# A change to a kernel

A Trainium2 kernel in raw Bass. Each change is traced through the code before it is run; then its result is given, and at the end why.

## The inputs

From the reference program:

~~~python
D_MODEL = 1024
BATCH = 1
SEQ = 512
DEPTH = 1
HEAD_DIM = 64
BRANCH_WIDTH = 8 * HEAD_DIM
RWKV_HEADS = BRANCH_WIDTH // HEAD_DIM
RWKV_WIDTH = BRANCH_WIDTH
RWKV_W_LORA = 64
RWKV_A_LORA = 64
RWKV_G_LORA = 128
RWKV_LN_EPS = 64e-5
NSA_HEADS = BRANCH_WIDTH // HEAD_DIM
NSA_KV_GROUPS = 2
NSA_WIDTH = BRANCH_WIDTH
NSA_KV_WIDTH = NSA_KV_GROUPS * HEAD_DIM
CMP_STRIDE = 16
CMP_LEN = 2 * CMP_STRIDE
CMP_HIDDEN = 256
SEL_BLOCK = 64
SEL_TOPK = 16
SEL_OVERLAP_W = (1.0, 2.0, 2.0, 2.0, 1.0)
SEL_FORCE_SCORE = 1e4
NSA_WINDOW = 512
Q_BLOCK = 128
SWA_HEADS = BRANCH_WIDTH // HEAD_DIM
SWA_KV_HEADS = 2
SWA_WIDTH = BRANCH_WIDTH
SWA_KV_WIDTH = SWA_KV_HEADS * HEAD_DIM
SWA_WINDOW = 128
REL_BUCKETS = 32
REL_MAX_DIST = 1024
FFN_HIDDEN = ((8 * D_MODEL + 3 * 256 - 1) // (3 * 256)) * 256
N_BRANCHES = 3
NORM_EPS = 1e-6
NEG_INF = -1e30
RWKV_COLS = 3 * RWKV_WIDTH + RWKV_W_LORA + RWKV_A_LORA + RWKV_G_LORA
NSA_COLS = NSA_WIDTH + 6 * NSA_KV_WIDTH + 3 * NSA_HEADS
~~~

The reference program's inputs, by name, type and shape:

~~~text
x: float32 [1, 512, 1024]
norm_pre_mix: float32 [1, 1024]
norm_post_mix: float32 [1, 1024]
norm_pre_ffn: float32 [1, 1024]
norm_post_ffn: float32 [1, 1024]
w_in: float32 [1, 1024, 6936]
rwkv_mu: float32 [1, 1792]
rwkv_w0: float32 [1, 512]
rwkv_w2: float32 [1, 64, 512]
rwkv_a0: float32 [1, 512]
rwkv_a2: float32 [1, 64, 512]
rwkv_g2: float32 [1, 128, 512]
rwkv_k_k: float32 [1, 512]
rwkv_k_a: float32 [1, 512]
rwkv_r_k: float32 [1, 8, 64]
rwkv_ln_w: float32 [1, 512]
rwkv_ln_b: float32 [1, 512]
nsa_pe_k: float32 [1, 32, 64]
nsa_pe_v: float32 [1, 32, 64]
nsa_ck_w1: float32 [1, 2048, 256]
nsa_ck_w2: float32 [1, 256, 64]
nsa_cv_w1: float32 [1, 2048, 256]
nsa_cv_w2: float32 [1, 256, 64]
swa_sinks: float32 [1, 8]
rel_bias: float32 [32, 16]
w_branch: float32 [1, 3, 512, 1024]
w_out: float32 [1, 1024, 1024]
ffn_w_gate: float32 [1, 1024, 2816]
ffn_w_up: float32 [1, 1024, 2816]
ffn_w_down: float32 [1, 2816, 1024]
~~~

## The kernel

This version passes the check below. Parts that the changes do not touch are left out, as marked.

~~~python
import numpy as np
import concourse.bass as bass
from concourse import mybir
F32 = mybir.dt.float32
F32R = mybir.dt.float32r
ALU = mybir.AluOpType
ACT = mybir.ActivationFunctionType
AX = mybir.AxisListType
T, D, P = 512, 1024, 128
HD, NH = 64, 8
BW = NH * HD
KC = D // P
RW_COLS, NSA_COLS, SWA_COLS = 3 * BW + 256, BW + 6 * 128 + 3 * NH, BW + 256
NSA0, SWA0 = RW_COLS, RW_COLS + NSA_COLS
GATE0 = SWA0 + SWA_COLS
FFN = 2816
NF = FFN // P
NCMP = T // 16 - 1
WIN = 128
C = 64
CH = 256
NEG = -1e30
EPS, LN_EPS = 1e-6, 64e-5
BUCKET0 = list(range(16)) + [16, 21, 27, 35, 46, 59, 77, 99, 128, 166, 216, 280, 363, 470]
PAR = {}
# ... lines 26 to 33 left out
CON = {}
# ... lines 35 to 39 left out
NCON, NCONP = _col, 384
CON["selT"] = NCON
def constants():
# ... lines 43 to 54 left out
        put(name, sum(joins[m] for m in sizes))
# ... lines 56 to 58 left out
    put("selT", np.tile(head.reshape(1, 4 * P) == np.arange(32)[:, None], (4, 1)))
# ... lines 60 to 67 left out
JOBS = []
# ... lines 69 to 74 left out
AT = {job[:3]: n for n, job in enumerate(JOBS)}
for _n in (0, 1, 2, 3, 6, 7, 8, 9, 10):
    JOBS.append(("nsa", _n, 0, 8))
NSA_LAST = len(JOBS) - 1
# ... lines 79 to 81 left out
GS = 3
# ... lines 83 to 90 left out
OUT0 = len(JOBS)
# ... lines 92 to 98 left out
ND = NF
for _n in range(ND):
    JOBS.append(("down", _n, 0, 8))
NJ = len(JOBS)
NRAW, NSPL = 4, 2
PIECE0 = NS0 + 5
POOL_HI = [1]
SPILLED = list(range(SW0, GC0))
NSTAGE = 2
LOADS = [2 if (j[0] in ("nsa", "swa") and j[1] < 4) or (j[0] == "branch" and j[1] % 3) else 1 for j in JOBS]
HOME = {OUT0 + 2: NSPL, OUT0 + 3: NSPL + 1, OUT0 + 4: NSPL + 2, OUT0 + 5: NSPL + 3, FF0: NSPL, FF0 + 1: NSPL + 1,
        DN0 + 18: NSPL + 4, DN0 + 19: NSPL + 5}
FREE = {OUT0 + 2: OUT0, OUT0 + 3: OUT0, OUT0 + 4: OUT0, OUT0 + 5: OUT0, OUT0 + 6: OUT0 + 1, OUT0 + 7: OUT0 + 2,
        FF0: OUT0 + 3, FF0 + 1: OUT0 + 4, FF0 + 2: FF0, FF0 + 3: FF0,
        DN0 + 18: DN0, DN0 + 19: DN0, DN0 + 20: DN0 + 17, DN0 + 21: DN0 + 18}
def is_cmp(n):
    return JOBS[n][0] == "cmp"
def group_of(n):
    return sum(not is_cmp(m) for m in range(n))
DENSE = [n for n in range(NJ) if not is_cmp(n)]
CMPS = [n for n in range(NJ) if is_cmp(n)]
def slot_of(n):
    return NSPL + 6 if is_cmp(n) else HOME.get(n, group_of(n) % NSPL)
def slot_free(n):
    if is_cmp(n):
        return CMPS[CMPS.index(n) - 1] + 1 if n > CMPS[0] else 0
    g = group_of(n)
    return FREE.get(n, DENSE[g - NSPL] + 1 if g >= NSPL else 0)
def width_of(n):
    return 8 if is_cmp(n) else JOBS[n][3]
def loaded_value(n):
    return 16 * sum(LOADS[m] for m in range(n % NRAW, n + 1, NRAW))
FILL = []
PT_UP = len(FILL); FILL += [4, 4, 8, 8, 20]
PT_CP = []
for _cp in range(4):
    PT_CP.append(len(FILL)); FILL += [3, 4, 4] + [2, 1, 1] * 2 + [1, 1, 1, 1, 1, 4]
PT_GN = len(FILL); FILL += [3, 6, 6, 6, 4, 4, 8, 8, 4, 4, 4]
STEPS = []
def heads_per_step(keys):
    return min(2, T // keys)
# ... lines 140 to 143 left out
NSA_STEPS = len(STEPS)
# ... lines 145 to 147 left out
NST = len(STEPS)
PT_ATT = len(FILL); FILL += [2] * (NST + 3)
_ends = np.cumsum([j[3] for j in JOBS[NS0:MERGE0]])
PT_TAIL = len(FILL); FILL += [5, 5, 5]
FILL += [_ends[-1] - sum(FILL)]
DONE = []
# ... lines 154 to 158 left out
FILLED = np.cumsum(FILL)
TAIL0 = NS0 + int(-(-(FILLED[PT_TAIL - 1] + 8) // 8))
ATT_JOB = NS0 + int(np.sum(_ends - 8 < FILLED[PT_ATT - 1] + 8))
assert all(j[3] == 8 for j in JOBS[NS0:MERGE0])
def keys_of(step):
    kind, i, j, b = STEPS[step]
    if kind == "cmp":
        return P
    return P * (i + 1) if kind == "nsa" else (WIN if i == 0 else 2 * WIN)
def group_of_step(step):
    return STEPS[step][1] + (4 if STEPS[step][0] == "swa" else 0)
GROUP_END = [max(n for n in range(NST) if group_of_step(n) == o) for o in range(8)]
def build(nc, x, w_in, w_branch, w_out, w_gate, w_up, w_down, w2, a2, g2, ck1, ck2, cv1, cv2, sinks, rel_bias,
# ... lines 172 to 174 left out
        def __init__(self, at):
            self.at = at
        def take(self, name, shape, dt=F32):
            n = (4 * int(np.prod(shape[1:])) + 31) // 32 * 32
            t = nc.alloc_sbuf_tensor_at(name, list(shape), dt, offset=self.at)
            self.at += n
            return t
    per = Region(base)
    CONP = per.take("CONP", [P, NCONP])
    PARC = per.take("PARC", [P, NPAR1 + NPAR2])
    MISC = per.take("MISC", [P, 96])
    RINV = per.take("RINV", [P, T])
    SQ = per.take("SQ", [P, 2, T])
    SSUM = per.take("SSUM", [P, T])
    WRAW = per.take("WRAW", [P, NRAW, 8, P])
    WHI = per.take("WHI", [P, NSPL, 8, P], F32R)
    WLO = per.take("WLO", [P, NSPL, 8, P], F32R)
    HHI = per.take("HHI", [P, KC, T], F32R)
    HLO = per.take("HLO", [P, KC, T], F32R)
    Z = per.at
    KB = 1024
    def at(name, kb, shape, dt=F32):
        return Region(Z + int(kb * KB)).take(name, shape, dt)
    RW = at("RW", 0, [P, 14, T])
    CUM = at("CUM", 28, [P, 4, T])
    AA = at("AA", 36, [P, 4, T])
    KK = at("KK", 44, [P, 4, T])
    AR = at("AR", 52, [P, 4, 2, P])
    BK = at("BK", 56, [P, 4, 2, P])
    BKT = at("BKT", 60, [P, 2, 4, P])
    SV = at("SV", 64, [P, 2, BW])
    G = at("G", 68, [P, 2, NH, P])
    AL = at("AL", 76, [P, NH, C])
    AM = at("AM", 78, [P, 2, NH, C])
    XX = at("XX", 82, [P, 2, 2, 4, C])
    UI = at("UI", 86, [P, 2, 4, C])
    NW = at("NW", 92, [P, 2, 2, 4, C])
# ... lines 212 to 214 left out
    ST = at("ST", 100, [P, 2, 4, C])
    MASK = at("MASK", 102, [P, NCON - NCONP])
    WA = at("WA", 108.5, [P, BW])
    PSH = at("PSH", 52, [P, 2, T + 1])
    DSH = at("DSH", 57, [P, T])
    TMP = at("TMP", 60, [P, 4, T])
    XTOK0 = at("XTOK0", 76, [P, 4, D])
    PRAW = at("PRAW", 52, [P, 2, P])
    NQ = at("NQ", 110.5, [P, 10, T])
    GL = at("GL", 130.5, [P, T])
    SELT = [at("SELT0", 130.5, [64, 4, P]), at("SELT1", 58, [64, 4, P])]
    SELR = [at("SELR0", 130.5, [64, 4, P], F32R), at("SELR1", 58, [64, 4, P], F32R)]
    O = at("O", 0, [P, 3, 4, T])
    VT = at("VT", 24, [P, 3, 4, P])
    SWQ = at("SWQ", 30, [P, 6, T])
    TBS = at("TBS", 42, [P, NH, 256])
    EB = at("EB", 50, [P, 3, 2, T + 8])
    PTB = at("PTB", 62.25, [P, 2, 2, T])
    TB = at("TB", 74, [P, NH, T])
    GATES = at("GATES", 90, [P, 15, T])
    XHI = [at("XHI0", 92, [P, 16, 2 * NCMP], F32R), at("XHI1", 76, [P, 16, 2 * NCMP], F32R)]
    XF = [at("XF0", 96, [P, 16, 2 * NCMP]), at("XF1", 80, [P, 16, 2 * NCMP])]
    XLO = [at("XLO0", 96, [P, 16, 2 * NCMP], F32R), at("XLO1", 80, [P, 16, 2 * NCMP], F32R)]
    CHI = at("CHI", 68, [P, 8, P], F32R)
    CLO = at("CLO", 72, [P, 8, P], F32R)
    HROOT = [SQ[0:32, 1, :], at("GNS", 56, [32, T])[:, :]]
    HINV = [at("HINV0", 128.5, [64, T], F32R), at("HINV1", 54, [64, T], F32R)]
    small = Region(Z + int(118.5 * KB))
    HGT = small.take("HGT", [P, 4, 2 * NCMP])
    KCT = small.take("KCT", [P, NCMP])
    GLT = small.take("GLT", [P, 4, 3 * NH])
    CW2 = small.take("CW2", [P, 2, 2, C])
    ECB = small.take("ECB", [P, 2, 4, 32])
    STAT = small.take("STAT", [P, 4, 3, 8])
    HG = SSUM[0:2 * NCMP, :].rearrange("p (k n) -> p k n", k=2)
    HT = at("HT", 72, [2 * NCMP, 2, CH])
    VCZ = at("VCZ", 108.5, [P, 4, 2, C])
    assert small.at <= Z + int(122.5 * KB)
    OHI = at("OHI", 24, [P, 3, 4, T], F32R)
    OLO = at("OLO", 48, [P, 3, 4, T], F32R)
    MHI = at("MHI", 0, [P, KC, T], F32R)
    MLO = at("MLO", 72, [P, KC, T], F32R)
    MT = at("MT", 122, [P, 2, T])
    DSH2 = at("DSH2", 126, [P, 2, T])
    XTOK = at("XTOK", 24, [P, 4, D])
    XWHI = at("XWHI", 40, [P, 4, 8, P], F32R)
    XWLO = at("XWLO", 56, [P, 4, 8, P], F32R)
    GPM = at("GPM", 16, [P, D])
    OX = at("OX", 100, [P, 2, D])
    X1TOK = at("X1TOK", 116, [P, 4, D])
    DHI = at("DHI", 0, [P, NF, T], F32R)
    DLO = at("DLO", 44, [P, NF, T], F32R)
    FT = at("FT", 88, [P, 6, T])
    YWHI = at("YWHI", 88, [P, 2, 8, P], F32R)
    YWLO = at("YWLO", 96, [P, 2, 8, P], F32R)
    GPF = at("GPF", 112, [P, D])
    OTOK = Region(Z - 32 * KB).take("OTOK", [P, 4, D])
    HOT = at("HOT", 24, [33, 1024])
    TBL = at("TBL", 28, [33, 16])
    VR = at("VR", 29, [8, 1024])
    SNK = MISC[:, 0:8]
    EPSC = MISC[:, 8:10]
    PCS = MISC[:, 10:18]
    CMAX, CWT = MISC[:, 42:50], MISC[:, 50:58]
    OMU = MISC[:, 80:94]
    NSNK = MISC[:, 72:80]
    FSS, FSTD, FBIAS, FRINV = (MISC[:, a:b] for a, b in ((46, 54), (54, 58), (58, 62), (62, 66)))
    OSS, OSTD, OBIAS, ORINV, XSS, XRINV = (MISC[:, a:b] for a, b in (
        (18, 26), (26, 30), (30, 34), (34, 38), (38, 42), (42, 46)))
    DIAG = SSUM[:, :].rearrange("p (t n) -> p t n", t=4)
    assert Z + 132.9 * KB <= 229344, (Z + 132.9 * KB)
    ident, bones, ones = CONP[:, 0:128], CONP[:, 128:256], CONP[:, 256:384]
    def mask(name, n=128):
        c = CON[name] - NCONP
        return MASK[:, c:c + n]
    def par(name, i):
        return PARC[:, PAR[name] + i:PAR[name] + i + 1]
    bias_rows = nc.dram_tensor("bias_rows", (8, 1024), F32, kind="Internal").ap()
    spilled = nc.dram_tensor("spilled", (len(SPILLED), P, T), F32, kind="Internal").ap()
    def stage(n):
        e = SPILLED.index(n)
        return SQ[:, e % NSTAGE, :]
    psum = [nc.alloc_psum_tensor(f"ps{n}", [P, T], F32) for n in range(8)]
    DB, R = psum[0:2], psum[2:8]
    DB4 = [DB[0], DB[1], R[0], R[1]]
    def head_cols(n, jj, sink=0):
        w = keys_of(n) + sink
        return slice(w * jj, w * jj + w)
    def out_bank(t, dh):
        return psum[(2, 3, 4, 5, 0, 1, 6, 7)[4 * dh + t]]
    def down_bank(t, dh):
        return psum[4 + t if dh == 0 else t]
    def x1_block(h, k):
        return psum[(2, 3, 0, 1, 2, 3, 4, 6)[4 * h + k // 2]][:, 256 * (k % 2):256 * (k % 2) + 256]
    def split_of(n):
        s = slot_of(n)
        if s < NSPL:
            return WHI[:, s, :, :], WLO[:, s, :, :]
        if s < NSPL + 4:
            return XWHI[:, s - NSPL, :, :], XWLO[:, s - NSPL, :, :]
        if s < NSPL + 6:
            return YWHI[:, s - NSPL - 4, :, :], YWLO[:, s - NSPL - 4, :, :]
        return CHI[:, :, :], CLO[:, :, :]
    sem = lambda name: nc.alloc_semaphore(name)
# ... lines 319 to 323 left out
    w_hi, w_lo, dense_done, dense_evac = sem("w_hi"), sem("w_lo"), sem("dense_done"), sem("dense_evac")
    prow_T, prow_ok, rel_mm, rel_ok, rel_tbl = sem("prow_T"), sem("prow_ok"), sem("rel_mm"), sem("rel_ok"), sem("rel_tbl")
    rel_in = sem("rel_in")
    xT_done, xsq_ok, xlo_ok, xsum_ok = sem("xT_done"), sem("xsq_ok"), sem("xlo_ok"), sem("xsum_ok")
    xhigh_ok = sem("xhigh_ok")
# ... lines 329 to 348 left out
    ohi_ok, olo_ok, gsig_ok, mt_ok, mhi_ok, mlo_ok = (sem(s) for s in (
        "ohi_ok", "olo_ok", "gsig_ok", "mt_ok", "mhi_ok", "mlo_ok"))
# ... lines 351 to 358 left out
    def chunked(w, c0, n=P):
        return w.rearrange("(k p) n -> p k n", p=P)[:, :, c0:c0 + n]
    def job_sources(n):
        kind, i, part, _ = JOBS[n]
        every, full = slice(0, P), slice(0, {"cmp": CH, "out": T, "down": T}.get(kind, P))
        if kind in ("nsa", "swa") and i < 4:
# ... lines 365 to 386 left out
    def spill_sem(n):
        return spill_out[SPILLED.index(n) % NSTAGE]
    def spilled_before(eng, n):
        jobs = [m for m in SPILLED if m < n]
        for s in spill_out:
            mine = [m for m in jobs if spill_sem(m) is s]
            if mine:
                eng.wait_ge(s, 16 * len(mine))
    def raw_of(n):
        slot = WRAW[:, n % NRAW, 0:width_of(n), :]
        wide = {"cmp": CH, "out": T, "down": T}.get(JOBS[n][0])
        return slot.rearrange("p k n -> p (k n)").rearrange("p (k n) -> p k n", n=wide) if wide else slot
    class Chain:
        def __init__(self, eng, name):
            self.eng, self.sem, self.n = eng, nc.alloc_semaphore(name), 0
        def do(self, ins):
            self.n += 1
            ins.then_inc(self.sem, 1)
        def link(self, ins):
            self.do(ins)
            self.eng.wait_ge(self.sem, self.n)
        def settle(self):
            self.eng.wait_ge(self.sem, self.n)
    selt = con[0:64, CON["selT"]:CON["selT"] + 4 * P].rearrange("h (m p) -> h m p", m=4)
    block = nc.Block()
    with block:
        @block.sync
        def _(sp):
            def x_tile(t):
                sp.dma_start(XTOK0[:, t, :], x[t * P:(t + 1) * P, :]).then_inc(x_in[t], 16)
            for t in range(3):
                x_tile(t)
            for n in range(FF0):
# ... lines 420 to 447 left out
                for part, cols, src in job_sources(n):
                    sp.dma_start(raw_of(n)[part, :, cols], src).then_inc(w_loaded[n % NRAW], 16)
            sp.wait_ge(dense_done, OUT0)
            sp.dma_start(XTOK[:, :, :], x.rearrange("(t p) d -> p t d", p=P)).then_inc(xtok_in, 16)
            sp.dma_start(GPM[:, :], bass.AP(par1.tensor, par1.offset + P * PAR["g_post_mix"], [[0, P], [1, D]])).then_inc(gpm_in, 16)
            wg, wu = (w.rearrange("(k p) n -> p k n", p=P) for w in (w_gate, w_up))
            with sp.Fori(0, NF // 2) as i:
                for u in range(4):
                    n = FF0 + u
                    sp.wait_ge(w_lo, i * 4 + (n - NRAW + 1))
                    sp.dma_start(WRAW[:, n % NRAW, :, :],
                                 (wg, wu)[u % 2][:, :, bass.ds(i * (2 * P) + P * (u // 2), P)])\
                        .then_inc(w_loaded[n % NRAW], 16)
            sp.dma_start(GPF[:, :], bass.AP(par1.tensor, par1.offset + P * PAR["g_post_ffn"], [[0, P], [1, D]])).then_inc(gpf_in, 16)
            for n in range(DN0, NJ):
                sp.wait_ge(w_lo, n - NRAW + 1)
                for part, cols, src in job_sources(n):
                    sp.dma_start(raw_of(n)[part, :, cols], src).then_inc(w_loaded[n % NRAW], 16)
            for t in range(4):
                for dh in range(2):
# ... lines 468 to 473 left out
        def _(pool):
            pool.memset(TBL[:, :], NEG).then_inc(rel_tbl, 1)
            pool.wait_ge(rel_tbl, 1)
            pool.dma_start(TBL[0:32, :], rel_bias).then_inc(rel_in, 16)
            def lo_part(n, chunks):
                hi, lo = split_of(n)
                return pool.tensor_tensor(lo[:, 0:chunks, :], WRAW[:, n % NRAW, 0:chunks, :],
                                          hi[:, 0:chunks, :].bitcast(F32), ALU.subtract)
            def hi_part(n, k0, k1):
                return pool.tensor_copy(WHI[:, slot_of(n), k0:k1, :], WRAW[:, n % NRAW, k0:k1, :])
            def whole_tile(n):
                if n in POOL_HI:
                    pool.wait_ge(w_loaded[n % NRAW], loaded_value(n))
                    pool.wait_ge(dense_done, slot_free(n))
                    hi_part(n, 0, width_of(n)).then_inc(w_hi, 1)
                pool.wait_ge(w_hi, n + 1)
                lo_part(n, width_of(n)).then_inc(w_lo, 1)
            for n in range(PIECE0):
                whole_tile(n)
            split = {"at": int(_ends[PIECE0 - NS0 - 1]), "pieces": 0}
            def split_upto(count):
                while split["at"] < min(count, int(_ends[TAIL0 - NS0 - 1])):
                    n = NS0 + int(np.sum(_ends <= split["at"]))
                    k = 8 - (int(_ends[n - NS0]) - split["at"])
                    if k == 0:
                        pool.wait_ge(w_loaded[n % NRAW], loaded_value(n))
                        pool.wait_ge(dense_done, slot_free(n))
                    hi = hi_part(n, k, k + 2)
                    split["pieces"] += 1
                    if k < 6:
                        hi.then_inc(hi_piece, 1)
                        pool.wait_ge(hi_piece, split["pieces"] - (n - PIECE0))
                    else:
                        hi.then_inc(w_hi, 1)
                        pool.wait_ge(w_hi, n + 1)
                    lo = pool.tensor_tensor(WLO[:, slot_of(n), k:k + 2, :], WRAW[:, n % NRAW, k:k + 2, :],
                                            WHI[:, slot_of(n), k:k + 2, :].bitcast(F32), ALU.subtract)
                    if k == 6:
                        lo.then_inc(w_lo, 1)
                    split["at"] += 2
            split_upto(int(_ends[ATT_JOB - NS0 - 2]))
# ... lines 515 to 551 left out
            for u in range(4):
                if u == 2:
                    pool.wait_ge(xtok_in, 16)
                    for n in range(8):
                        t, cols = n // 2, slice(T * (n % 2), T * (n % 2) + T)
                        pool.wait_ge(ox_ok, n + 1)
                        pool.tensor_tensor(X1TOK[:, t, cols], OX[:, t % 2, cols], XTOK[:, t, cols], ALU.add).then_inc(x1_ok, 1)
                pool.wait_ge(w_hi, FF0 + u + 1)
                lo_part(FF0 + u, 8).then_inc(w_lo, 1)
            with pool.Fori(0, NF // 2 - 1) as i:
                for u in range(4, 8):
                    pool.wait_ge(w_hi, i * 4 + (FF0 + u + 1))
                    lo_part(FF0 + u, 8).then_inc(w_lo, 1)
            for n in range(DN0, NJ):
                pool.wait_ge(w_hi, n + 1)
                lo_part(n, 8).then_inc(w_lo, 1)
            for t in range(4):
                pool.wait_ge(dn_ox, 2 * t + 1)
                pool.tensor_tensor(OTOK[:, t, 0:T], OTOK[:, t, 0:T], X1TOK[:, t, 0:T], ALU.add).then_inc(fin_pool, 1)
        @block.scalar
        def _(act):
# ... lines 573 to 577 left out
            def hi_part(n):
                act.wait_ge(w_loaded[n % NRAW], loaded_value(n))
                if slot_free(n):
                    act.wait_ge(dense_done, slot_free(n))
                if n in (2, TAIL0):
                    act.wait_ge(w_hi, n)
                act.activation(split_of(n)[0][:, 0:width_of(n), :], WRAW[:, n % NRAW, 0:width_of(n), :],
                               ACT.Copy).then_inc(w_hi, 1)
            def x_square(t):
                act.wait_ge(x_in[t], 16)
                act.activation(SQ[:, :, :].rearrange("p a t -> p (a t)"), XTOK0[:, t, :], ACT.Square,
                               accum_out=XSS[:, t:t + 1]).then_inc(xsq_ok, 1)
# ... lines 590 to 594 left out
            for k in range(KC):
                act.wait_ge(xT_done, k + 1)
                act.activation(HHI[:, k, :], psum[k][:, :], ACT.Identity, scale=par("g_pre_mix", k)).then_inc(xhigh_ok, 1)
            act.wait_ge(xsq_ok, 2)
            act.wait_ge(xsum_ok, 2)
            act.activation(XRINV, XSS, ACT.Sqrt, scale=1.0 / D, bias=EPSC[:, 0:1]).then_inc(norm_std, 1)
            def x_high(kv):
                act.wait_ge(xf_ok, 4 * kv + 4)
                act.activation(XHI[kv][:, :, :], XF[kv][:, :, :], ACT.Copy).then_inc(xhi_ok, 1)
# ... lines 604 to 635 left out
            def chunk_exps(cp):
                at0 = slice(cp * P, (cp + 1) * P)
                act.activation(E1[:, :, :], CUM[:, :, at0], ACT.Exp).then_inc(exp_ok, 1)
                act.activation(E2[:, :, :], CUM[:, :, at0], ACT.Exp, scale=-1.0).then_inc(exp_ok, 1)
            def flat4(ap):
                return ap.rearrange("p m n -> p (m n)")
# ... lines 642 to 729 left out
            def second_half(n):
                act.wait_ge(p_T, n + 1)
                if n >= 2:
                    act.wait_ge(pv_mm, n - 1)
                w = keys_of(n) * max(1, len(STEPS[n][2]))
                act.activation(PTB[:, n % 2, 1, 0:w], R[3][:, 0:w], ACT.Copy).then_inc(pt_act, 1)
            def group_out(o):
                act.wait_ge(pv_mm, GROUP_END[o] + 1)
                act.activation(O[:, 1 + o // 4, :, P * (o % 4):P * (o % 4) + P],
                               R[4 + o % 2][:, :].rearrange("p (a b) -> p a b", a=4), ACT.Copy).then_inc(o_ev, 1)
# ... lines 740 to 759 left out
            def mixed_high(d):
                act.wait_ge(mt_ok, d + 1)
                act.activation(MHI[:, d, :], MT[:, d % 2, :], ACT.Copy).then_inc(mhi_ok, 1)
            for d in range(KC):
                if d >= GS:
# ... lines 765 to 774 left out
            for n in range(OUT0 + 2, FF0):
                hi_part(n)
            act.wait_ge(dense_done, OUT0 + 4)
            for t in range(4):
                if t >= 2:
                    act.wait_ge(o_sq, t - 1)
                act.activation(SQ[:, t % 2, :], out_bank(t, 0)[:, :], ACT.Square, accum_out=OSS[:, t:t + 1]).then_inc(o_sq, 1)
            hi_part(FF0)
            hi_part(FF0 + 1)
            def out_stats(t):
                if t < 3:
                    act.wait_ge(out_t, t + 1)
                else:
                    act.wait_ge(dense_done, FF0)
                act.wait_ge(o_sq, 3 + t)
                act.activation(SQ[:, t % 2, :], out_bank(t, 1)[:, :], ACT.Square, accum_out=OSS[:, 4 + t:5 + t]).then_inc(o_sq, 1)
                act.wait_ge(o_sq, 5 + t)
                act.wait_ge(o_bias, 1)
                act.activation(OSTD[:, t:t + 1], OSS[:, 4 + t:5 + t], ACT.Sqrt, scale=1.0 / D,
                               bias=OBIAS[:, t:t + 1]).then_inc(o_std, 1)
            def x1_stats(t):
                act.wait_ge(x1_ok, 2 * t + 2)
                act.activation(XTOK[:, t, :], X1TOK[:, t, :], ACT.Square,
                               accum_out=XSS[:, t:t + 1]).then_inc(x1_sq, 1)
            def h2_high(h):
                act.wait_ge(x1T, 2 * h + 2)
                for k in range(KC):
                    act.activation(HHI[:, k, 256 * h:256 * h + 256], x1_block(h, k), ACT.Identity,
                                   scale=par("g_pre_ffn", k)).then_inc(h2hi_ok, 1)
# ... lines 804 to 816 left out
            hi_part(FF0 + 3)
            def hi_loop(n, i, chunks):
                act.wait_ge(w_loaded[n % NRAW], i * 16 + loaded_value(n))
                act.wait_ge(dense_done, i * 4 + (n - NSPL + 1))
                act.activation(WHI[:, n % NSPL, 0:chunks, :], WRAW[:, n % NRAW, 0:chunks, :],
                               ACT.Copy).then_inc(w_hi, 1)
            def ffn_act(f, i):
                act.wait_ge(ff_gate, i * 2 + (f + 1))
                act.activation(FT[:, 3 * (f % 2) + 1, :], FT[:, 3 * (f % 2), :], ACT.Sigmoid).then_inc(ff_sig, 1)
                act.wait_ge(ff_hid, i * 2 + (f + 1))
                act.activation(DHI[:, bass.ds(i * 2 + f, 1), :],
                               FT[:, 3 * (f % 2) + 2, :], ACT.Copy).then_inc(ff_hi, 1)
# ... lines 829 to 845 left out
            for n in range(DN0 + 1, NJ):
# ... lines 847 to 849 left out
                if n == DN0 + 13:
                    act.wait_ge(dense_done, DN0 + 11)
                    for t in range(4):
                        if t >= 2:
# ... lines 854 to 866 left out
        def _(dve):
# ... lines 868 to 870 left out
            def evac_rinv(n, dst):
                dve.wait_ge(dense_done, n + 1)
                return dve.tensor_tensor(dst, DB[group_of(n) % 2][:, :], RINV[:, :], ALU.mult)
            def evac(n):
# ... lines 875 to 878 left out
                if kind in ("nsa", "swa") and i < 4:
                    dst = NQ[:, i, :] if kind == "nsa" else stage(n)
                    dve.wait_ge(dense_done, n + 1)
                    ins = dve.scalar_tensor_tensor(out=dst, in0=DB[group_of(n) % 2][:, :], scalar=HD ** -0.5,
                                                   in1=RINV[:, :], op0=ALU.mult, op1=ALU.mult)
# ... lines 884 to 890 left out
            def gelu():
                dve.wait_ge(cmp_read, 1)
                link(dve.tensor_tensor(HT[:, :, :], HG[:, :, :], HG[:, :, :], ALU.mult))
                link(dve.tensor_scalar(HT[:, :, :], HT[:, :, :], 0.044715, 1.0, ALU.mult, ALU.add))
                dve.tensor_tensor(HT[:, :, :], HT[:, :, :], HG[:, :, :], ALU.mult).then_inc(hg_u, 1)
            def gelu_end():
                dve.wait_ge(hg_t, 1)
                link(dve.scalar_tensor_tensor(out=HG[:, :, :], in0=HT[:, :, :], scalar=1.0, in1=HG[:, :, :],
                                              op0=ALU.add, op1=ALU.mult))
                dve.tensor_scalar(HG[:, :, :], HG[:, :, :], 0.5, None, ALU.mult).then_inc(hg_ok, 1)
            def compress_in(kv, quarter):
                dve.wait_ge(dense_evac, group_of(AT["nsa", 4 + kv, 0]) + 1)
                pe = PARC[:, PAR["pe"] + 32 * kv:PAR["pe"] + 32 * kv + 32].rearrange("p (j l) -> p j l", l=2)
                l, g = quarter // 2, quarter % 2
                p = slice(64 * g, 64 * g + 64)
                src = NQ[p, 4 + kv, :]
                v = bass.AP(src.tensor, src.offset + l, [list(src.ap[0]), [2, 16], [16, NCMP]])
                dve.tensor_tensor(XF[kv][64 * l:64 * l + 64, :, g * NCMP:(g + 1) * NCMP], v,
                                  pe[p, :, l:l + 1].broadcast_to([64, 16, NCMP]), ALU.add).then_inc(xf_ok, 1)
            def compress_low(kv):
                dve.wait_ge(xhi_ok, kv + 1)
                dve.tensor_tensor(XLO[kv][:, :, :], XF[kv][:, :, :], XHI[kv][:, :, :].bitcast(F32), ALU.subtract)\
                   .then_inc(xsplit_ok, 1)
            def evacs(point):
                while NS0 + state["evac"] < DONE[point]:
                    n = NS0 + state["evac"]
                    evac(n)
                    state["evac"] += 1
# ... lines 919 to 921 left out
            def x_square(t):
                dve.wait_ge(x_in[t], 16)
                dve.tensor_tensor_reduce(TMP[:, 0:2, :].rearrange("p a t -> p (a t)"), XTOK0[:, t, :], XTOK0[:, t, :],
                                         1.0, 0.0, ALU.mult, ALU.add, XSS[:, t:t + 1]).then_inc(xsum_ok, 1)
# ... lines 926 to 930 left out
            for k in range(KC):
                dve.wait_ge(xhigh_ok, k + 1)
                dve.scalar_tensor_tensor(out=HLO[:, k, :], in0=psum[k][:, :], scalar=par("g_pre_mix", k),
                                         in1=HHI[:, k, :].bitcast(F32), op0=ALU.mult, op1=ALU.subtract).then_inc(xlo_ok, 1)
            dve.wait_ge(xsum_ok, 1)
            x_square(3)
# ... lines 937 to 945 left out
            def mixed(n, i):
                bank, cur = DB[group_of(n) % 2], PSH[:, i % 2, 1:T + 1]
                dve.wait_ge(dense_done, n + 1)
                do(dve.scalar_tensor_tensor(out=RW[:, i, :], in0=bank[:, :], scalar=OMU[:, i:i + 1], in1=RINV[:, :],
                                            op0=ALU.mult, op1=ALU.mult))
                dve.tensor_tensor(cur, bank[:, :], RINV[:, :], ALU.mult).then_inc(dense_evac, 1)
                chain.settle()
                dve.wait_ge(dense_evac, group_of(n) + 1)
                dve.scalar_tensor_tensor(out=RW[:, i, :], in0=PSH[:, i % 2, 0:T], scalar=par("mu", i), in1=RW[:, i, :],
                                         op0=ALU.mult, op1=ALU.add).then_inc(mixed_ok, 1)
            def inverse_split(v):
                hi, lo = HINV[v][0:32, :], HINV[v][32:64, :]
                link(dve.reciprocal(HROOT[v], HROOT[v]))
                link(dve.tensor_copy(hi, HROOT[v]))
                return dve.tensor_tensor(lo, HROOT[v], hi.bitcast(F32), ALU.subtract)
            for n in range(NS0):
# ... lines 962 to 989 left out
                if i == 12:
                    dve.wait_ge(kk_bc, 1)
                    dve.wait_ge(kk_raw, 4)
                    for m in range(4):
                        dve.scalar_tensor_tensor(out=KK[:, m, :], in0=R[m][:, :], scalar=-1.0, in1=KK[:, m, :],
                                                 op0=ALU.mult, op1=ALU.mult).then_inc(kk_ok, 1)
            dve.wait_ge(dense_done, CMPS[-1] + 1)
            dve.tensor_copy(HG[:, :, :], R[4][0:2 * NCMP, :].rearrange("p (k n) -> p k n", k=2)).then_inc(cmp_read, 1)
            dve.wait_ge(hot_in, 48)
# ... lines 999 to 1014 left out
            def two(ap):
                return ap.rearrange("p m (c t) -> p m c t", c=2)
            def scaled_bk(cp):
                at0 = slice(cp * P, (cp + 1) * P)
                dve.wait_ge(exp_ok, 2 * cp + 2)
                if cp:
                    dve.wait_ge(bkt_T, cp)
                do(dve.tensor_tensor(BK[:, :, :, 0:C], two(AA[:, :, at0]), two(E2[:, :, :]), ALU.mult))
                do(dve.tensor_tensor(BK[:, :, :, C:P], two(RW[:, 4:8, at0]), two(E2[:, :, :]), ALU.mult))
            blocks = lambda ap: ap.rearrange("p (a b) -> p a b", b=C)
            every = lambda name: mask(name, C).unsqueeze(1).broadcast_to([P, NH, C])
            def eye(p0, p1):
                return mask("eye", C)[p0:p1, :].unsqueeze(1).broadcast_to([p1 - p0, 4, C])
# ... lines 1028 to 1051 left out
                def am(n):
                    dve.tensor_tensor(AM[:, n % 2, :, :], AL[:, :, :], every(("m1", "m6", "m24", "m32")[n]),
                                      ALU.mult).then_inc(am_ok, 1)
                def masked(c, q):
                    dve.tensor_tensor(G[:, c, 4 * q:4 * q + 4, :], R[2 + 2 * c + q][:, :].rearrange("p (a b) -> p a b", a=4),
                                      mask("maskG").unsqueeze(1).broadcast_to([P, 4, P]), ALU.mult).then_inc(g_ok, 1)
# ... lines 1058 to 1125 left out
            def gn_bonus(m):
                dve.wait_ge(gn_bmm, m + 1)
                dve.tensor_tensor(AA[:, m, :], R[4][:, :], RW[:, 8 + m, :], ALU.mult).then_inc(gn_b, 1)
# ... lines 1129 to 1170 left out
            def bias_of(tiles, h, at0, n, step=1):
                full = tiles[:, h, :]
                return bass.AP(full.tensor, full.offset + at0, [list(full.ap[0]), [-step, n]])
# ... lines 1174 to 1206 left out
            def weights(n):
                kind, i, j, b = STEPS[n]
                dve.wait_ge(p_exp, n + 1)
                if kind == "cmp":
                    e = ECB[:, :, :, :].rearrange("p g j c -> p (g j) c")[:, :, 0:8 * i + 7]
                    link(dve.tensor_reduce(CWT, e, AX.X, ALU.add))
                    link(dve.tensor_scalar(CWT, CWT, 1e-30, None, ALU.max))
                    link(dve.reciprocal(CWT, CWT))
                    dve.tensor_tensor(CWT, CWT, GLT[:, i, 0:NH], ALU.mult).then_inc(rd_ok, 1)
                    return
                dve.reciprocal(STAT[:, n % 4, 2, 0:2 * len(j)], STAT[:, n % 4, 1, 0:2 * len(j)]).then_inc(rd_ok, 1)
            def first_half(n):
                dve.wait_ge(p_T, n + 1)
                if n >= 2:
                    dve.wait_ge(pv_mm, n - 1)
                w = keys_of(n) * max(1, len(STEPS[n][2]))
                dve.tensor_copy(PTB[:, n % 2, 0, 0:w], R[2][:, 0:w]).then_inc(pt_dve, 1)
# ... lines 1224 to 1233 left out
            def split_o(b, m):
                dve.wait_ge(ohi_ok, 4 * b + m + 1)
                dve.tensor_tensor(OLO[:, b, m, :], O[:, b, m, :], OHI[:, b, m, :].bitcast(F32), ALU.subtract)\
                   .then_inc(olo_ok, 1)
# ... lines 1238 to 1244 left out
            def mixed_low(d):
                dve.wait_ge(mhi_ok, d + 1)
                dve.tensor_tensor(MLO[:, d, :], MT[:, d % 2, :], MHI[:, d, :].bitcast(F32), ALU.subtract).then_inc(mlo_ok, 1)
            for d in range(KC):
                gates = GATES[:, 3 * d % 15:3 * d % 15 + 3, :]
                for b in range(3):
                    dve.wait_ge(gsig_ok, 3 * d + b + 1)
                    dve.wait_ge(dense_done, n + 1)
                    if b == 0:
                        if d >= 2:
# ... lines 1255 to 1269 left out
            mixed_low(KC - 1)
            dve.wait_ge(mlo_ok, KC)
            dve.wait_ge(o_sq, 4)
            dve.tensor_scalar(OBIAS, OSS[:, 0:4], 1.0 / D, EPS, ALU.mult, ALU.add).then_inc(o_bias, 1)
            dve.wait_ge(gpm_in, 16)
            def x_out(t):
                dve.wait_ge(o_std, t + 1)
                link(dve.reciprocal(ORINV[:, t:t + 1], OSTD[:, t:t + 1]))
                for dh in range(2):
                    if t >= 2:
                        dve.wait_ge(x1_ok, 2 * (t - 2) + dh + 1)
                    cols = slice(T * dh, T * dh + T)
                    dve.scalar_tensor_tensor(out=OX[:, t % 2, cols], in0=out_bank(t, dh)[:, :], scalar=ORINV[:, t:t + 1],
                                             in1=GPM[:, cols], op0=ALU.mult, op1=ALU.mult).then_inc(ox_ok, 1)
            def h2_low(h):
                for k in range(KC):
                    dve.wait_ge(h2hi_ok, 8 * h + 2 * (k // 2) + 2)
                    cols = slice(256 * h, 256 * h + 256)
                    dve.scalar_tensor_tensor(out=HLO[:, k, cols], in0=x1_block(h, k), scalar=par("g_pre_ffn", k),
                                             in1=HHI[:, k, cols].bitcast(F32), op0=ALU.mult, op1=ALU.subtract).then_inc(h2lo_ok, 1)
# ... lines 1290 to 1302 left out
            with dve.Fori(0, NF // 2) as i:
                for f in range(2):
                    b = 3 * f
                    dve.wait_ge(dense_done, i * 4 + (FF0 + 2 * f + 1))
                    dve.tensor_tensor(FT[:, b, :], DB4[2 * f][:, :], RINV[:, :], ALU.mult).then_inc(ff_gate, 1)
                    dve.wait_ge(ff_sig, i * 2 + (f + 1))
# ... lines 1309 to 1312 left out
                    dve.wait_ge(ff_x, i * 4 + (2 * f + 2))
                    dve.wait_ge(dense_done, i * 4 + (FF0 + 2 * f + 2))
                    dve.tensor_tensor(FT[:, b + 2, :], FT[:, b, :], DB4[2 * f + 1][:, :], ALU.mult).then_inc(ff_hid, 1)
                    dve.wait_ge(ff_hi, i * 2 + (f + 1))
# ... lines 1317 to 1324 left out
                link(dve.reciprocal(FRINV[:, t:t + 1], FSTD[:, t:t + 1]))
                for dh in range(2):
                    cols = slice(T * dh, T * dh + T)
                    dve.scalar_tensor_tensor(out=OTOK[:, t, cols], in0=down_bank(t, dh)[:, :], scalar=FRINV[:, t:t + 1],
                                             in1=GPF[:, cols], op0=ALU.mult, op1=ALU.mult).then_inc(dn_ox, 1)
                dve.wait_ge(dn_ox, 2 * t + 2)
                dve.tensor_tensor(OTOK[:, t, T:D], OTOK[:, t, T:D], X1TOK[:, t, T:D], ALU.add).then_inc(fin_dve, 1)
        @block.tensor
        def _(pe):
            dense = {"n": 0, "k": 0}
            def rhs(n, k):
                kind, i, part, _ = JOBS[n]
                if kind == "cmp":
                    kv, c = i, 4 * part + k
                    return XHI[kv][:, c, :], XLO[kv][:, c, :]
                if kind == "branch":
                    return OHI[:, i % 3, k, :], OLO[:, i % 3, k, :]
                return HHI[:, k, :], HLO[:, k, :]
            def product(dst, n, k, hi, lo, start, stop):
                s = group_of(n) % NSPL
                pe.matmul(dst, WHI[:, s, k, :], hi, start=start, stop=False)
                pe.matmul(dst, WHI[:, s, k, :], lo, start=False, stop=False)
                return pe.matmul(dst, WLO[:, s, k, :], hi, start=False, stop=stop)
            def cmp_product(n, k, hi, lo, start, stop):
                kv = JOBS[n][1]
                dst, cols = R[4][0:2 * NCMP, CH * kv:CH * kv + CH], slice(2 * k, 2 * k + 2)
                whi, wlo = (w[:, cols, :].rearrange("p k n -> p (k n)") for w in split_of(n))
                pe.matmul(dst, hi, whi, start=start, stop=False)
                pe.matmul(dst, lo, whi, start=False, stop=False)
                return pe.matmul(dst, hi, wlo, start=False, stop=stop)
            def steps(count):
                for _ in range(count):
                    n, k = dense["n"], dense["k"]
                    kind, i, part, chunks = JOBS[n]
                    g = group_of(n)
                    if k == 0:
                        pe.wait_ge(w_lo, n + 1)
                        if g >= 2 and kind != "cmp":
                            pe.wait_ge(dense_evac, g - 1)
                        if kind == "cmp":
                            pe.wait_ge(xsplit_ok, i + 1)
                        if kind == "branch":
                            pe.wait_ge(olo_ok, 4 * (i % 3) + 4)
                    if n == 0:
                        pe.wait_ge(xlo_ok, k + 1)
                    hi, lo = rhs(n, k)
                    if kind == "cmp":
                        last = cmp_product(n, k, hi, lo, part == 0 and k == 0, part == 3 and k == 3)
                    else:
                        last = product(DB[g % 2][:, :], n, k, hi, lo, k == 0, k == chunks - 1)
                    dense["k"] += 1
                    if k == chunks - 1:
                        last.then_inc(dense_done, 1)
                        dense["n"], dense["k"] = n + 1, 0
            def fill(point):
                steps(FILL[point])
            def upto(n):
                steps(sum(j[3] for j in JOBS[dense["n"]:n]))
            def tr(dst, src, n=P):
                return pe.transpose(dst, src, ident[0:n, 0:n])
            pe.wait_ge(con_in, 16)
            def x_transpose(t, k):
                return tr(psum[k][:, t * P:(t + 1) * P], XTOK0[:, t, k * P:(k + 1) * P])
            for t in range(3):
                pe.wait_ge(x_in[t], 16)
                for k in range(KC - 1):
                    x_transpose(t, k)
            pe.wait_ge(par_in, 32)
            tr(R[5][:, 0:NPAR1], PRAW[0:NPAR1, 0, :], NPAR1)
            tr(R[5][:, P:P + NPAR2], PRAW[0:NPAR2, 1, :], NPAR2).then_inc(prow_T, 1)
            pe.wait_ge(x_in[3], 16)
            for k in range(KC - 1):
                x_transpose(3, k).then_inc(xT_done, 1)
            pe.wait_ge(prow_ok, 2)
            for t in range(4):
                last = x_transpose(t, KC - 1)
            last.then_inc(xT_done, 1)
            steps(8)
            steps(4)
            pe.wait_ge(diag_ok, 4)
# ... lines 1405 to 1435 left out
            def values_T(cp):
                flat = RW[:, :, :].rearrange("p a t -> p (a t)")
                for c in range(2):
                    for m in range(4):
                        at0 = (8 + m) * T + cp * P + c * C - C
                        last = tr(R[c][:, m * P:(m + 1) * P], flat[:, at0:at0 + P])
                last.then_inc(vt_T, 1)
# ... lines 1443 to 1445 left out
            for cp in range(4):
# ... lines 1447 to 1461 left out
                XC, XS = XX[:, :, 0, :, :], XX[:, :, 1, :, :]
                N, NT = NW[:, :, 0, :, :], NW[:, :, 1, :, :]
                WT, F = N, NT
                def a_of(n):
                    return AM[:, n % 2, :, :].rearrange("p (c m) n -> p c m n", c=2)
                def both_chunks(banks, sources, places, lhsT, rhs):
                    for m in range(4):
                        for q in range(2):
                            for c in range(2):
                                p = half[sources[c][q]]
                                last = pe.matmul(banks[c][half[places[c][q]], m * C:(m + 1) * C], lhsT[p, c, m, :],
                                                 rhs[p, c, m, :], start=True, stop=True)
                    last.then_inc(inv_mm, 1)
# ... lines 1475 to 1486 left out
                for t in range(2):
                    dv, ac = 16 * cp + 2 + 6 * t, 18 * cp + 8 * t
                    A = a_of(1 + t)
# ... lines 1490 to 1577 left out
            def gn_bonus(m):
                pe.wait_ge(gn_bp, m + 1)
                if m:
                    pe.wait_ge(gn_b, m)
                pe.matmul(R[4][:, :], bones, CUM[:, m, :], start=True, stop=True).then_inc(gn_bmm, 1)
# ... lines 1583 to 1688 left out
                    for jj in range(len(j)):
                        to = head_cols(n, jj).start
                        for k in range(kb):
                            for g in range(2):
                                last = pe.matmul(bank[half[g], j[jj] * P:(j[jj] + 1) * P], VT[:, b, i + 1 - kb + k, half[g]],
                                                 PTB[:, n % 2, g, to + k * P:to + (k + 1) * P],
                                                 start=opens and jj == 0 and k == 0, stop=k == kb - 1, skip_group_check=True)
                last.then_inc(pv_mm, 1)
            for n in range(NST + 3):
                if n < NST:
                    qk(n)
                fill(PT_ATT + n)
                if 2 <= n < NST + 2:
                    p_transpose(n - 2)
                if n >= 3:
                    pv(n - 3)
            for i in range(4):
                fill(PT_TAIL + i)
            assert dense["n"] == MERGE0
            steps(sum(j[3] for j in JOBS[MERGE0:OUT0]))
            def out_product(dst, j, kk, t, start, stop):
                k, cols = 2 * (j % 4) + kk, slice(t * P, (t + 1) * P)
                whi, wlo = (w.rearrange("p k n -> p (k n)")[:, T * kk:T * kk + T] for w in split_of(OUT0 + j))
                pe.matmul(dst, MHI[:, k, cols], whi, start=start, stop=False)
                pe.matmul(dst, MLO[:, k, cols], whi, start=False, stop=False)
                return pe.matmul(dst, MHI[:, k, cols], wlo, start=False, stop=stop)
            def x1_transposes(t):
                for k in range(KC):
                    last = tr(x1_block(t // 2, k)[:, P * (t % 2):P * (t % 2) + P], X1TOK[:, t, k * P:(k + 1) * P])
                last.then_inc(x1T, 1)
            for j in range(4):
                pe.wait_ge(w_lo, OUT0 + j + 1)
                for kk in range(2):
                    pe.wait_ge(mlo_ok, 2 * j + kk + 1)
                    for t in range(4):
                        last = out_product(out_bank(t, 0)[:, :], j, kk, t, j == 0 and kk == 0, j == 3 and kk == 1)
                last.then_inc(dense_done, 1)
            pe.wait_ge(dense_evac, group_of(OUT0))
            for t in range(4):
                for j in range(4, 8):
                    if t == 0:
                        pe.wait_ge(w_lo, OUT0 + j + 1)
                    for kk in range(2):
                        last = out_product(out_bank(t, 1)[:, :], j, kk, t, j == 4 and kk == 0, j == 7 and kk == 1)
                    if t == 3 and j == 4:
                        pe.wait_ge(x1_ok, 4)
                        x1_transposes(0)
                        x1_transposes(1)
                if t < 3:
                    last.then_inc(out_t, 1)
                else:
                    last.then_inc(dense_done, 4)
            def first_half_tile(u, h, chunks=range(KC)):
                hi, lo = split_of(FF0 + u)
                cols = slice(256 * h, 256 * h + 256)
                for k in chunks:
                    if u == 0 and h:
                        pe.wait_ge(h2lo_ok, 8 + k + 1)
                    pe.matmul(DB4[u][:, cols], hi[:, k, :], HHI[:, k, cols], start=k == 0, stop=False)
                    pe.matmul(DB4[u][:, cols], hi[:, k, :], HLO[:, k, cols], start=False, stop=False)
                    last = pe.matmul(DB4[u][:, cols], lo[:, k, :], HHI[:, k, cols], start=False, stop=k == KC - 1)
                return last
            def ffn_tile(i, f, u):
                n = FF0 + 2 * f + u
                pe.wait_ge(w_lo, i * 4 + (n + 1))
                for k in range(8):
                    last = product(DB4[2 * f + u][:, :], n, k, HHI[:, k, :], HLO[:, k, :], k == 0, k == 7)
                last.then_inc(dense_done, 1)
            pe.wait_ge(h2lo_ok, 8)
            pe.wait_ge(w_lo, FF0 + 1)
            first_half_tile(0, 0)
            pe.wait_ge(x1_ok, 6)
            x1_transposes(2)
            pe.wait_ge(w_lo, FF0 + 2)
            first_half_tile(1, 0, range(2))
            pe.wait_ge(x1_ok, 8)
            x1_transposes(3)
            first_half_tile(1, 0, range(2, KC))
            first_half_tile(0, 1).then_inc(dense_done, 1)
            first_half_tile(1, 1).then_inc(dense_done, 1)
            pe.wait_ge(diag_ok, 8)
            pe.matmul(R[5][:, :], ones, SSUM[:, :], start=True, stop=True).then_inc(norm_ss, 1)
            ffn_tile(0, 1, 0)
            ffn_tile(0, 1, 1)
            with pe.Fori(1, NF // 2) as i:
                for f in range(2):
                    pe.wait_ge(ff_hid, i * 2 + (f - 1))
                    ffn_tile(i, f, 0)
                    ffn_tile(i, f, 1)
            def down_product(t, j, kk, start, stop):
                k, cols, dst = 2 * (j % 11) + kk, slice(t * P, (t + 1) * P), down_bank(t, j // 11)[:, :]
                whi, wlo = (w.rearrange("p k n -> p (k n)")[:, T * kk:T * kk + T] for w in split_of(DN0 + j))
                pe.matmul(dst, DHI[:, k, cols], whi, start=start, stop=False)
                pe.matmul(dst, DLO[:, k, cols], whi, start=False, stop=False)
                return pe.matmul(dst, DHI[:, k, cols], wlo, start=False, stop=stop)
            for j in range(18):
                pe.wait_ge(w_lo, DN0 + j + 1)
                if j < 11:
                    pe.wait_ge(ff_lo, 2 * j + 2)
                for kk in range(2):
                    for t in range(4):
                        last = down_product(t, j, kk, j % 11 == 0 and kk == 0, j == 10 and kk == 1)
                last.then_inc(dense_done, 1)
            for t in range(4):
                for j in range(18, ND):
                    if t == 0:
                        pe.wait_ge(w_lo, DN0 + j + 1)
                    for kk in range(2):
                        last = down_product(t, j, kk, False, j == ND - 1 and kk == 1)
                last.then_inc(dn_t, 1)
def kernel(**inputs):
# ... lines 1800 to 1818 left out
    args = [nc.dram_tensor(name, value.shape, F32, kind="ExternalInput").ap() for name, value in arrays.items()]
    out = nc.dram_tensor("out_0", (T, D), F32, kind="ExternalOutput").ap()
# ... lines 1821 to 1824 left out
~~~

## The check

Each version is built for the chip and then run in the instruction-level simulator with its race detector on. The run must end, and the outputs must be finite and agree with the reference within bounds. A version can fail by a data race, a semaphore race, a deadlock, NaN or inf, wrong values, a read of memory that it has not written, or a refusal by the build. The simulator fills memory that was never written with NaN and refuses most reads of bytes that still belong to an earlier tile. The race detector takes semaphore waits and drains, with what follows from them, as order. Queue order serves between TensorE's matmuls and transposes, except in the row-tile case below; on another engine it does not order a compute instruction's write after an earlier compute instruction's read, whatever the distance. It also counts as data races, when nothing orders them, two engines on one PSUM bank and 32-partition quadrant, reads included; two matmuls from different row tiles of one tiling mode into one bank and quadrant; and two Pool instructions in which different Q7 cores both read or both write the same 16 partitions, the cores being counted from each operand's start partition. A wait on an engine's compute instruction covers its earlier compute instructions. Most reads of SBUF or PSUM bytes last written under another tensor's name are refused, padding included.

## Change 1, to the kernel above

~~~diff
--- before.py
+++ after.py
@@ -1352,26 +1352,44 @@
                 pe.matmul(dst, hi, whi, start=start, stop=False)
                 pe.matmul(dst, lo, whi, start=False, stop=False)
                 return pe.matmul(dst, hi, wlo, start=False, stop=stop)
+            def products_of(n):
+                ks = range(JOBS[n][3])
+                if n == 0:
+                    late = [("low", k - 2) for k in range(2, len(ks) + 2)]
+                    early = [[("x_high", k), ("x_low", k)] for k in ks]
+                    return early[0] + early[1] + sum(([late[k - 2]] + early[k] for k in ks[2:]), []) + late[-2:]
+                return [(part, k) for k in ks for part in ("x_high", "x_low")] + [("low", k) for k in ks]
             def steps(count):
                 for _ in range(count):
                     n, k = dense["n"], dense["k"]
                     kind, i, part, chunks = JOBS[n]
                     g = group_of(n)
                     if k == 0:
-                        pe.wait_ge(w_lo, n + 1)
+                        pe.wait_ge(*((w_lo, n + 1) if kind == "cmp" else (w_hi, n + 1)))
                         if g >= 2 and kind != "cmp":
                             pe.wait_ge(dense_evac, g - 1)
                         if kind == "cmp":
                             pe.wait_ge(xsplit_ok, i + 1)
                         if kind == "branch":
                             pe.wait_ge(olo_ok, 4 * (i % 3) + 4)
-                    if n == 0:
-                        pe.wait_ge(xlo_ok, k + 1)
-                    hi, lo = rhs(n, k)
                     if kind == "cmp":
+                        hi, lo = rhs(n, k)
                         last = cmp_product(n, k, hi, lo, part == 0 and k == 0, part == 3 and k == 3)
                     else:
-                        last = product(DB[g % 2][:, :], n, k, hi, lo, k == 0, k == chunks - 1)
+                        order = products_of(n)
+                        first_low = min(a for a, (which, _) in enumerate(order) if which == "low")
+                        whi, wlo = split_of(n)
+                        for a in range(3 * k, 3 * k + 3):
+                            which, c = order[a]
+                            hi, lo = rhs(n, c)
+                            if n == 0 and which == "x_low":
+                                pe.wait_ge(xlo_ok, c + 1)
+                            if n == 0 and which == "x_high":
+                                pe.wait_ge(xhigh_ok, c + 1)
+                            if a == first_low:
+                                pe.wait_ge(w_lo, n + 1)
+                            last = pe.matmul(DB[g % 2][:, :], (wlo if which == "low" else whi)[:, c, :],
+                                             lo if which == "x_low" else hi, start=a == 0, stop=a == 3 * chunks - 1)
                     dense["k"] += 1
                     if k == chunks - 1:
                         last.then_inc(dense_done, 1)
@@ -1716,12 +1734,26 @@
                 for k in range(KC):
                     last = tr(x1_block(t // 2, k)[:, P * (t % 2):P * (t % 2) + P], X1TOK[:, t, k * P:(k + 1) * P])
                 last.then_inc(x1T, 1)
-            for j in range(4):
+            pe.wait_ge(w_hi, OUT0 + 1)
+            pe.wait_ge(mlo_ok, 2)
+            for kk in range(2):
+                whi = split_of(OUT0)[0].rearrange("p k n -> p (k n)")[:, T * kk:T * kk + T]
+                for t in range(4):
+                    cols = slice(t * P, (t + 1) * P)
+                    pe.matmul(out_bank(t, 0)[:, :], MHI[:, kk, cols], whi, start=kk == 0, stop=False)
+                    pe.matmul(out_bank(t, 0)[:, :], MLO[:, kk, cols], whi, start=False, stop=False)
+            pe.wait_ge(w_lo, OUT0 + 1)
+            for kk in range(2):
+                wlo = split_of(OUT0)[1].rearrange("p k n -> p (k n)")[:, T * kk:T * kk + T]
+                for t in range(4):
+                    last = pe.matmul(out_bank(t, 0)[:, :], MHI[:, kk, t * P:(t + 1) * P], wlo, start=False, stop=False)
+            last.then_inc(dense_done, 1)
+            for j in range(1, 4):
                 pe.wait_ge(w_lo, OUT0 + j + 1)
                 for kk in range(2):
                     pe.wait_ge(mlo_ok, 2 * j + kk + 1)
                     for t in range(4):
-                        last = out_product(out_bank(t, 0)[:, :], j, kk, t, j == 0 and kk == 0, j == 3 and kk == 1)
+                        last = out_product(out_bank(t, 0)[:, :], j, kk, t, False, j == 3 and kk == 1)
                 last.then_inc(dense_done, 1)
             pe.wait_ge(dense_evac, group_of(OUT0))
             for t in range(4):
~~~

### Trace

1. The diff, in order.
- `products_of(n)` is new. It orders the 24 products of a dense job: all high-weight products first and the low ones last. Job 0 has an interleaved order of its own.
- In `steps`, the wait at k == 0 moves from `w_lo` to `w_hi` for non-cmp jobs. It touches WHI and WLO slots 0/1 and CHI/CLO.
- In `steps`, job 0's per-k wait `xlo_ok, k + 1` goes. Per-product waits on `xhigh_ok` and `xlo_ok` replace it, and `w_lo` is awaited at the first low product. It touches HHI, HLO, DB[0] = psum[0] and DB[1] = psum[1].
- The output section peels j = 0: 16 high-weight matmuls after `w_hi` and `mlo_ok` 2, then 8 low ones after `w_lo`. It touches psum[2..5], MHI and MLO. The loop then starts at j = 1 with start False.

2. Is the product list complete and in range? For n = 0, `early[0] + early[1]` gives 4 entries. k = 2..7 adds 3 each, which is 18, and `late[-2:]` adds 2, for 24 in all. `late` holds low 0..7: six go in the loop and two at the end, so each product appears once. Step k takes a = 3k..3k+2, k = 7 ends at 23, and stop falls at a == 23. For other jobs 16 high products precede 8 low ones. `first_low` is 16, so it is reached in step k = 5, or at a = 4 (step 1) for job 0. Closed by `range(3 * k, 3 * k + 3)`.

3. Does a partial fill break accumulation? A fill may stop after any k. The next one resumes at `dense["k"]` in the same bank, with start only at a == 0. The bank stays DB[g % 2] for the job. `split_of(n)` gives `group_of(n) % NSPL` for jobs before OUT0, since HOME holds only OUT0 and later keys, so the slot equals the former `s`. Closed.

4. Can `w_hi` be met by the wrong increments? It has two incrementers.
- Job 0 is ACT's. Pool's job 1 copy follows `whole_tile(0)`, which waits `w_hi, 1`. ACT waits `w_hi` 2 before job 2 through `if n in (2, TAIL0)`.
- At PIECE0, Pool has already waited `w_hi, PIECE0` in `whole_tile(PIECE0 - 1)`. At TAIL0, ACT waits `w_hi` TAIL0.
So the value n+1 always means job n's high part. For pieces, `w_hi` rises on the k == 6 piece. Pieces 0, 2 and 4 are earlier Pool instructions, and Pool has already waited on `hi_piece` for them. Closed.

5. Do low parts arrive before use? `if a == first_low: pe.wait_ge(w_lo, n + 1)` precedes the first WLO read, and the later lows follow it in PE order. `w_lo` for a pieced job rises at k == 6, after its earlier pieces. Cmp jobs still wait `w_lo` first. The wait has the same value as before, only later, so it adds no cycle. Slot reuse still rests on `dense_done`, incremented by the last matmul of the job. TensorE matmuls complete in program order, as the Trainium skill's TensorE page states. Closed.

6. Job 0: who else uses the bank it writes? `x_transpose(t, 0)` put x chunk 0 in `psum[0]`. ACT reads it: `act.activation(HHI[:, k, :], psum[k][:, :], ...).then_inc(xhigh_ok, 1)`. DVE then reads the same bank: `dve.wait_ge(xhigh_ok, k + 1)`, followed by `dve.scalar_tensor_tensor(out=HLO[:, k, :], in0=psum[k][:, :], ...).then_inc(xlo_ok, 1)`. Job 0 has g = 0, so its destination is `DB[0][:, :]`, which is psum[0], all partitions and all 512 columns.

7. First trip, new code, n = 0, k = 0:
- PE waits `w_hi` 1. Since g = 0, no `dense_evac` wait applies.
- a = 0 is ("x_high", 0). PE waits `xhigh_ok` 1 and issues a matmul into psum[0] with start=True.
- a = 1 is ("x_low", 0). Only here does PE wait `xlo_ok` 1.
The increment `xhigh_ok` = 1 is exactly what releases DVE's read of psum[0]. PE and DVE are thus released by the same event, one to overwrite the bank and the other to read it. The removed line `pe.wait_ge(xlo_ok, k + 1)` stood before the first matmul. It protected psum[0] as well as HLO.

8. Does another PE wait order the DVE read before a = 0? Before `steps(8)`, PE passes `con_in`, `x_in`, `par_in` and `prow_ok` 2. These concern loads and the PARC parameters, and the DVE instruction needs `xhigh_ok` 1 in any case, which comes later. The last transposes go to psum[7] and wait on nothing from the HLO loop. `prow_ok` cannot depend on the HLO read either: that read needs `par("g_pre_mix", k)` itself.

9. Could `w_hi` 1 carry the order? It comes from ACT's `hi_part(0)`, whose call is in left-out lines, either 590–594 or after 603. `hi_part` itself waits only `w_loaded`, since slot_free(0) is 0. If the call stood after `act.wait_ge(xsum_ok, 2)`, it would follow DVE's `x_square(3)`, which comes after the HLO loop. The order would then hold through that wait. If it stands before the k loop, nothing on ACT waits for the HLO reads. The code that was removed waited `xlo_ok` chunk by chunk after `w_lo` 1. Those waits would be idle under the late placement, as would the new interleaving of job 0's products with `xlo_ok`. The early placement fits the printed structure, but the call itself is not visible.

10. With the early placement, the matmul to psum[0] and the DVE read of psum[0] are unordered and share all four quadrants. The Trainium skill's PSUM page says two engines on one bank and quadrant at once is a collision, and that the guard belongs at bank × quadrant. The detector counts the pair as a data race, and DVE could also read product sums as x.

11. Does job 1 have the same fault in psum[1]? Its first matmul follows all of job 0, including `xlo_ok` 8 at ("x_low", 7). DVE has then read every bank. Closed. Within job 0, `x_high` k reads HHI[k] after `xhigh_ok` k+1 and `x_low` k reads HLO[k] after `xlo_ok` k+1. Those operands are safe; only the destination is not.

12. Later dense jobs: the bank's evacuation is still awaited by `dense_evac, g - 1` at k == 0. Branch jobs still wait `olo_ok, 4 * (i % 3) + 4`, and each OLO write itself waits `ohi_ok`, so OHI is covered too. Closed.

13. The output section: `mlo_ok` 2 covers MLO 0 and 1. Each of those waited `mhi_ok`, so MHI 0 and 1 are covered. `w_hi, OUT0 + 1` covers split_of(OUT0)[0], and `w_lo` precedes the wlo reads. kk = 0 opens each of psum[2..5] with start=True over the whole bank, and kk = 1 accumulates. `dense_done` rises once, as before. For j = 1..3 start is False and `stop` stays at j == 3, kk == 1, so 24 products per j are preserved. The old first matmul waited `mlo_ok` 1 and the new one waits 2, both of which DVE reaches without dense_done OUT0+1. Closed.

14. Weighing: the weight-side change, the counts and the output section hold. The one open access is the first matmul of job 0, which enters psum[0] on `xhigh_ok` 1 while DVE's HLO read of psum[0] is released by that same value. Only a late, unseen `hi_part(0)` would close it. The forecast is a data race on PSUM bank 0, flagged at the start of the dense work.

Verdict before the run: it fails with a data race (chance of passing: 9 in 100).

### Result

The version failed with a data race.

~~~text
PsumBankConflict: PSUM bank conflict (core 0): PE WRITE(ps0) and the earlier DVE READ(ps0) both use PSUM bank 0, partitions 0-31, and nothing orders them: the earlier instruction is DVE instruction #7 and engine PE is only synchronized with DVE instructions through #6.
Prior Instruction I-2500 : DVE TensorScalarPtr wait:S[xhigh_ok]>=1 out=[dt.float32r@HLO_59_set:[[4096, 128], [1, 512]]] in=[dt.float32@ps0_set:[[512, 128], [1, 512]], dt.float32@PARC_50_set:[[138, 128], [1, 1]], dt.float32@HHI_58_set:[[4096, 128], [1, 512]]] op0=AluOpType.mult reverse0=False op1=AluOpType.subtract reverse1=False apply_transpose=False is_tensor_scalar_addr=False is_scalar_tensor_tensor=True is_tensor_tensor_scan=False negate_second_output=False  update:S[xlo_ok]++1
Current Instruction I-3967 :  PE Matmult wait:S[xhigh_ok]>=1 out=[dt.float32@ps0_set:[[512, 128], [1, 512]]] in=[dt.float32r@HHI_58_set:[[4096, 128], [1, 512]], dt.float32r@WHI_56_set:[[2048, 128], [1, 128]]] start_tensor_calc=True stop_tensor_calc=False tile_size=(128, 128) tile_position=(0, 0) 
~~~

## Trying a fix

Steps 7 and 10 found this fault. DVE instruction #7, I-2500, reads ps0 after `xhigh_ok` 1. PE's I-3967, the product at a == 0, writes ps0 on that same value and is ordered with DVE only through #6. The repair can restore `xlo_ok` 1 before a == 0.

~~~diff
--- before.py
+++ after.py
@@ -1383,5 +1383,5 @@
                             which, c = order[a]
                             hi, lo = rhs(n, c)
-                            if n == 0 and which == "x_low":
+                            if n == 0 and (which == "x_low" or a == 0):
                                 pe.wait_ge(xlo_ok, c + 1)
                             if n == 0 and which == "x_high":
~~~

At a == 0, c is 0, so PE waits `xlo_ok` 1, the completion of DVE's read of psum[0], before the opening write. DVE reaches that increment from the transposes and `xhigh_ok` 1, without any product, so no cycle arises. Job 1 enters psum[1] after `xlo_ok` 8. The remaining risk is a second fault hidden by this early stop, in the moved `w_hi` waits or the output section; both were traced as ordered. Chance of passing: 91 in 100.

The patched version passed the check.

The run confirms that the wait for `xlo_ok` 1 at a == 0 orders DVE's read before the first write to psum[0], and that no second fault was hidden behind it; the patched version was not run on a chip. The patch cures the fault. It gives up only the overlap of job 0's first product with DVE's HLO chunk 0. The following `xhigh_ok` 1 wait is already implied, and no other place needs mending.

## Why change 1 failed

The deciding rule, that two engines on one bank and quadrant must be ordered, is in the message and on the Trainium skill's PSUM page. Before change 1, `pe.wait_ge(xlo_ok, k + 1)` stood before job 0's first matmul and protected the bank as well as HLO. A chip is exposed to `PSUM_COLLISION` and wrong data, and the start matmul can also overwrite x before DVE reads it; not run.

The trace in hindsight. Step 7 decided it, by setting the first matmul's `xhigh_ok` 1 beside the wait that releases DVE's read. Step 2 has one false part: "For other jobs 16 high products precede 8 low ones. `first_low` is 16". Branch jobs index `OHI[:, i % 3, k, :]`, which has four chunks, so they have 8 high and 4 low products, and `first_low` is 8, reached at k = 2. Step 1's "the 24 products of a dense job" is false for the same jobs, which have 12. The finding is unaffected.

Step 9 rested on the left-out place of `hi_part(0)`. The message settles the doubt: no path ordered the DVE read, so the late placement that would have closed the race is not there. Steps 12 and 13 name no second fault, and the patched version retains the output section and passes.

To carry over. When matmuls move ahead of a wait for an operand, check whether that wait also kept the destination PSUM bank free for another engine's last read or write, above all where the first job reuses a bank that staged its own input.
